# A change to a kernel

A Trainium2 kernel in raw Bass. Each change is traced through the code before it is run; then its result is given, and at the end why.

## The inputs

From the reference program:

~~~python
D_MODEL = 1024
BATCH = 1
SEQ = 256
DEPTH = 2
D_MIX = D_MODEL
HG_HEADS = 4
HG_DK = 64
HG_DV = 64
HG_QK = HG_HEADS * HG_DK
HG_W = HG_HEADS * HG_DV
GD_HEADS = 4
GD_DK = 128
GD_DV = 128
GD_QK = GD_HEADS * GD_DK
GD_W = GD_HEADS * GD_DV
RG_W = D_MIX - HG_W - GD_W
RG_BLOCKS = 4
RG_BD = RG_W // RG_BLOCKS
RG_C = 8.0
CONV_W = 4
D_FF = 2816
CHUNK = 64
EPS = 1e-6
SPLIT_SIZES = (HG_QK, HG_QK, HG_W, HG_W, GD_QK, GD_QK, GD_W, GD_W, GD_HEADS, GD_HEADS, RG_W, RG_W)
SPLIT_POINTS = tuple(int(p) for p in np.cumsum(SPLIT_SIZES)[:-1])
N_IN = int(sum(SPLIT_SIZES))
DEPTH_2 = 1
PLE_DIM = 256
RET_HEADS = 4
RET_QK_DIM = 256
RET_V_DIM = 512
RET_CHUNK = 128
RET_ROPE_BASE = 10000.0
DIL_GROUPS = ((128, 1), (512, 4), (2048, 16))
DIL_SLOTS = 8
DIL_HEAD_DIM = 64
DIL_BLOCK = 128
ROPE_THETA = 500000.0
ROPE_DIM = DIL_HEAD_DIM // 4
D_FF_2 = 4 * D_MODEL
RET_QK_W = RET_HEADS * RET_QK_DIM
RET_V_W = RET_HEADS * RET_V_DIM
DIL_HEADS = len(DIL_GROUPS) * DIL_SLOTS
def setup_inputs(seed=0):
    out = dict(first_inputs(seed))
    for name, value in second_inputs(seed + 1).items():
        if name != "x":
            out[name + "_2"] = value
    return out
def setup_inputs(seed=0):
    import zlib
    import numpy as np
    out = dict(_drawn_inputs(seed))
    spreads = {}
    factors = {'hg_norm_w': 4.696,
     'gd_norm_w': 3.373,
     'rg_br': 6.645,
     'rg_bi': 4.56,
     'norm_ffn2': 3.65,
     'b_gate_2': 8.0,
     'g_post_mix_2': 4.082,
     'g_pre_mlp_2': 12.963,
     'g_post_mlp_2': 19.656,
     'g_pre_ple_2': 33.549,
     'b_ple_gate_2': 64.0,
     'g_post_ple_2': 25.806}
    for name, (base, spread) in spreads.items():
        noise = np.random.default_rng([zlib.crc32(name.encode()), seed]).standard_normal(out[name].shape)
        drawn = base * np.exp(spread * noise) if base else spread * noise
        out[name] = jnp.asarray(drawn.astype(out[name].dtype))
    for name, factor in factors.items():
        out[name] = (out[name] * factor).astype(out[name].dtype)
    return out
~~~

## The kernel

This version passes the check below. Parts that the changes do not touch are left out, as marked.

~~~python
from contextlib import ExitStack
import numpy as np
import concourse.bass as bass
from concourse import mybir
ALU = mybir.AluOpType
ACT = mybir.ActivationFunctionType
AX = mybir.AxisListType
F32 = mybir.dt.float32
F32R = mybir.dt.float32r
I32 = mybir.dt.int32
P = 128
T = 256
# ... lines 13 to 18 left out
PANEL = KD * PC
# ... lines 20 to 29 left out
RAW_SLOTS, SPLIT_SLOTS, OP_SLOTS = 3, 2, 4
# ... lines 31 to 38 left out
NCOL = 0
# ... lines 40 to 92 left out
def build(nc, ap, out, stop_at=None):
    ctx = ExitStack()
    with ctx:
# ... lines 96 to 98 left out
        def sem(name):
            if name not in sems:
                sems[name] = ctx.enter_context(nc.semaphore(name))
            return sems[name]
        raw = sb("raw", [P, RAW_SLOTS, PANEL])
# ... lines 104 to 115 left out
        cols = sb("cols", [P, NCOL])
# ... lines 117 to 132 left out
        def c(name, i=0, n=1, rows=P):
            o = COL_AT[name] + i
            return cols[0:rows, o:o + n]
# ... lines 136 to 224 left out
        schedule, panels, ops = [], [], []
        bank_users = []
        n_col = n_act = n_dve = n_row = 0
        count = {"norm": 0, "fill": 0, "x": 0, "normed": 0, "group": 0, "turn": 0}
# ... lines 229 to 232 left out
        def panel(src, kt, ncols, kind, xop, ready, **more):
            nonlocal n_col, n_act, n_dve, n_row
            r = dict(p=len(panels), src=src, kt=kt, nc=ncols, kind=kind, xop=xop, ready=ready, **more)
            if kind != "row" and early[0]:
                n_scaled[0] += 1
                r.update(xop=g_op(early[1]["ops"]), ready=[], gained=count["fill"] if early[0] == EARLY else None, scaled=n_scaled[0],
                         norm=count["norm"], fill=early[1], half=EARLY - early[0])
# ... lines 240 to 255 left out
            panels.append(r)
            schedule.append(("panel", r))
            return r
        def wide(w, c0, ready, dst, between=None):
            nonlocal n_col, n_act
            for half in range(2):
                if half and between:
                    between()
                get = (lambda kk, half=half: u_op(4 * half + kk))
                r = dict(p=len(panels), src=w[:, 4 * half:4 * half + 4, c0:c0 + 2 * PC], kt=KD // 2, nc=2 * PC, kind="W",
                         xop=get, ready=ready, half=half, c=n_col, by="act", dst=dst)
                panels.append(r)
# ... lines 268 to 274 left out
        def resident(w, xop, ready, dst):
            nonlocal n_col, n_act
            r = dict(p=len(panels), src=kpn(w), kt=2, nc=D, kind="P", xop=xop, ready=ready, c=n_col, by="act", dst=dst,
# ... lines 278 to 283 left out
            panels.append(r)
            schedule.append(("panel", r))
            return r
        def step(name, **more):
            schedule.append((name, dict(panel=len(panels), nx=count["x"], op=len(ops), **more)))
        def g_op(n_ops):
            def get(kk):
                return tuple(gained_chunk(t, n_ops, kk // 2)[:, kk % 2, :] for t in (op_hi, op_lo))
            return get
        def u_op(kk):
            return u_hi[:, kk, :], u_lo[:, kk, :]
        def fill(**more):
            count["fill"] += 1
            early[0] = EARLY
            early[1] = dict(n=count["fill"], panel=len(panels), ops=len(ops), **more)
            return count["fill"]
        def norm_sum(src, next_="x_update", **more):
            count["norm"] += 1
            step("norm_sum", n=count["norm"], src=src, x=count["x"], group=count["group"], next=next_, fill=count["fill"], inside=0, c=n_col, **more)
            return count["norm"]
        def pre_norm(gain, at):
            step("gained", gain=gain, at=at, n=count["fill"] + 1)
            n = norm_sum("x", "fill", gain=gain, at=at)
            f = fill(norm=n, gain=gain, at=at)
            return f
        def x_update(kind, **more):
            count["x"] += 1
            step("x_update", kind=kind, group=count["group"], first=0, **more)
            if kind in ("half", "whole"):
# ... lines 313 to 320 left out
        def op_tiles(r):
            def get(kk):
                s = r["r"] % OP_SLOTS
                return op_hi[:, s, T * kk:T * kk + T], op_lo[:, s, T * kk:T * kk + T]
            return get
        def kpn(w):
            return w.rearrange("(k p) n -> p k n", p=P)
        def row_gemm_panel(w, i, r, first, last, base=None, woven=False, by_token=False):
            if r is not None:
                ready = [("op_ready", r["r"] + 1)]
                r["panel"] = len(panels)
                get = op_tiles(r)
            else:
                ready = base[0]
                get = (lambda kk, i=i: base[1](2 * i + kk))
            if first and acc_reader[0]:
                ready = ready + [acc_reader[0]]
            p = panel(kpn(w)[:, 2 * i:2 * i + 2, :], 2, D, "row", get, ready, first=first, last=last, woven=woven, by_token=by_token)
# ... lines 339 to 344 left out
        def ffn(layer, gain, gate, up, down):
# ... lines 346 to 370 left out
            x_update("half")
        def mixer(l):
# ... lines 373 to 418 left out
            for i in range(1, 7):
                step("gd_y", l=l, i=i)
                for half in range(2):
                    if n < 9 and (half == 0 or i <= 3):
                        step("hg_level", l=l, n=n, evac=e)
                        n += 1
                    if half == 0:
                        step("gd_z", l=l, i=i)
                    if n <= 9 and (half == 0 or i <= 3) and n + 2 < 8:
# ... lines 428 to 460 left out
        def second_block():
# ... lines 462 to 556 left out
            p_op["panel"] = len(panels)
# ... lines 558 to 563 left out
            for i in range(16):
# ... lines 565 to 573 left out
                r = operand(hid[:, len(ops) % 2, :], [("hid_ready", i + 1)] + [("panel_used", len(panels) + 1)] * (i == 0))
# ... lines 575 to 594 left out
        if stop_at in (None, "first", "mix2", "mlp2"):
            second_block()
        for i, (what, r) in enumerate(schedule):
            if what == "x_update":
                r["gained"] = next((w for w, _ in schedule[i + 1:] if w in ("gained", "norm_sum")), None) == "gained"
        n_inside, n_first, last_x, last_row = 0, 0, None, None
        for what, r in schedule:
            if what == "x_update":
                last_x = r
                if r["kind"] not in ("half", "whole") and r["gained"]:
                    n_first += 1
                    r["first"] = n_first
            if what == "norm_sum" and r["next"] == "fill" and r["n"] > 1:
                r["first"] = last_x["first"]
            if what == "panel" and r.get("gained") and r["norm"] > 1:
                r["by_chunk"] = True
                r["first_half"] = last_x["first"]
                if last_x["first"] and panels[r["p"] - 1]["kind"] != "P":
                    r["pair"] = panels[r["p"] + 1]
                    r["pair"]["paired"] = True
            if what == "norm_sum" and r["next"] == "x_update":
                n_inside += 1
                r["inside"] = n_inside
                if r["src"] != "gated":
                    last_row["sums"] = r
# ... lines 620 to 625 stand in the diff
            if b < 3:
                eng.wait_ge(sem(f"first_{part}"), 3 * p + b + 1)
            else:
                eng.wait_ge(sem(f"w_{part}_ready"), p + 1)
        def split_view(t, r):
            return t[:, r["p"] % SPLIT_SLOTS, 0:r["kt"] * r["nc"]]
        def col_bank(r):
            return bank[2] if r.get("in_dil") else colb[:, r["c"] % 3, :]
        def col_bank_free(eng, n):
            by, done = bank_users[n]
            eng.wait_ge(sem(f"{by}_evac"), done)
        def bank_done(eng, r, b):
            if b < 3:
                eng.wait_ge(sem("acc_bank"), 3 * (r["group"] - 1) + b + 1)
            else:
                eng.wait_ge(sem("panel_used"), r["panel"])
        def log1p(eng, link, o, e, s, q):
            link(eng.tensor_tensor(s, s, e, ALU.mult))
            link(eng.tensor_tensor(q, s, s, ALU.mult))
            link(eng.tensor_scalar(o, q, 2.0 / 17, 2.0 / 15, ALU.mult, ALU.add))
            for d in (13, 11, 9, 7, 5, 3, 1):
                link(eng.tensor_tensor(o, o, q, ALU.mult))
                link(eng.tensor_scalar(o, o, 2.0 / d, None, ALU.add))
            link(eng.tensor_tensor(o, o, s, ALU.mult))
        def angles(eng, link, ang, turns, o, part, shift_turns, shift):
            magic = 12582912.0
            tt, ts = eng.tensor_tensor, eng.tensor_scalar
            link(ts(turns, ang, 1.0 / (2 * np.pi), shift_turns, ALU.mult, ALU.add))
            link(ts(turns, turns, magic, None, ALU.add))
            link(ts(turns, turns, magic, None, ALU.subtract))
            c1, c2 = 6.28125, float(np.float32(2 * np.pi - 6.28125))
            c3 = float(2 * np.pi - 6.28125 - np.float64(np.float32(2 * np.pi - 6.28125)))
            link(ts(o, turns, -c1, None, ALU.mult))
            link(tt(o, o, ang, ALU.add))
            for c_ in (c2, c3):
                link(ts(part, turns, -c_, None, ALU.mult))
                link(tt(o, o, part, ALU.add))
            link(ts(o, o, shift, 3.1415925, ALU.add, ALU.min))
            return ts(o, o, -3.1415925, None, ALU.max)
# ... lines 665 to 688 stand in the diff
                        sp.dma_start(rg_w[:, :], ap["rg_w"]).then_inc(sem("rg_w_loaded"), 16)
                    if p >= RAW_SLOTS:
                        sp.wait_ge(sem("w_hi_ready"), p - RAW_SLOTS + 1)
                        sp.wait_ge(sem("w_lo_ready"), p - RAW_SLOTS + 1)
                    dst = raw[:, p % RAW_SLOTS, 0:r["kt"] * r["nc"]].rearrange("p (k n) -> p k n", k=r["kt"])
                    sp.dma_start(dst, r["src"]).then_inc(sem(f"raw_loaded{p % RAW_SLOTS}"), 16)
            for b in range(4):
                sp.wait_ge(sem("x_updated"), 4 * (n_x - 1) + b + 1)
                sp.dma_start(out[:, 2 * b:2 * b + 2, :], x[:, 2 * b:2 * b + 2, :]).then_inc(sem("stored"), 16)
            sp.wait_ge(sem("stored"), 64)
        @block.gpsimd
        def _(pool):
            chain = [0]
            tt, ts = pool.tensor_tensor, pool.tensor_scalar
            def link(ins):
                chain[0] += 1
                ins.then_inc(sem("pool_chain"), 1)
                pool.wait_ge(sem("pool_chain"), chain[0])
            def rg_scan(r):
                l = r["l"]
                ra, rbx = rt, r_ig[:, 2:4, :]
                pool.wait_ge(sem("rg_tc"), l + 1)
                link(tt(rbx, rbx, xc, ALU.mult))
                pool.wait_ge(sem("rg_rcp"), l + 1)
                link(tt(rbx, rbx, rrcp, ALU.mult))
                link(ts(ra, rt, -1.0, 1.0, ALU.mult, ALU.add))
# ... lines 715 to 759 left out
            for b in range(4):
                pool.wait_ge(sem(f"x_loaded{b}"), 16)
# ... lines 762 to 767 left out
        def _(pe):
            def mm(o, a, b, start=True, stop=True):
                return pe.matmul(o, a, b, start=start, stop=stop, skip_group_check=True)
            def row_part(r, part):
                wh = split_view(w_hi, r).rearrange("p (k n) -> p k n", k=r["kt"])
                wl = split_view(w_lo, r).rearrange("p (k n) -> p k n", k=r["kt"])
                op_ready = dict(r["ready"]).get("op_ready")
                if part == 1:
                    pe.wait_ge(sem("w_lo_ready"), r["p"] + 1)
                if part == 2 and op_ready:
                    pe.wait_ge(sem("op_ready"), op_ready)
                for kk in range(r["kt"]):
                    xh, xl = r["xop"](kk)
                    for i in range(4 if r["by_token"] else 0):
                        last = mm(bank[i], (xh, xh, xl)[part][:, P * (i // 2):P * (i // 2) + P],
                                  (wh, wl, wh)[part][:, kk, 2 * T * (i % 2):2 * T * (i % 2) + 2 * T],
                                  r["first"] and part == 0 and kk == 0, False)
                    for m in range(0 if r["by_token"] else KD):
                        last = mm(acc[:, T * m:T * m + T], (wh, wl, wh)[part][:, kk, P * m:P * m + P], (xh, xh, xl)[part],
                                  r["first"] and part == 0 and kk == 0 and m % 2 == 0, False)
                return last
            def col_part(r, part, b, stop=False):
                w = split_view((w_hi, w_hi, w_lo)[part], r).rearrange("p (k n) -> p k n", k=r["kt"])
                u_ready = dict(r["ready"]).get("u_ready")
                if r["p"] < 2:
                    if part != 1:
# ... lines 794 to 800 stand in the diff
                if u_ready and part < 2:
                    pe.wait_ge(sem(("u_hi_ready", "u_ready")[part]), u_ready - 3 + b)
                for kk in (2 * b, 2 * b + 1):
                    if r.get("gained") and part == 0:
                        if kk == 0 and r.get("first_half"):
                            pe.wait_ge(sem("g_first"), r["first_half"])
                        elif kk == 1 or kk % 2 == 0:
                            pe.wait_ge(sem("g_hi_ready"), 4 * (r["gained"] - 1) + b + 1)
                    xh, xl = r["xop"](kk)
                    xo = (xh, xl, xh)[part]
                    for m in range(max(r["nc"] // P, 1)):
                        o, m_ = col_bank(r)[:, T * m:T * m + T], slice(P * m, P * m + P)
                        pair = (w[:, kk, m_], xo) if r["kind"] == "A" else (xo[:, m_], w[:, kk, :])
                        last = mm(o, *pair, part == 0 and kk == 0 and m == 0, stop and kk == 2 * b + 1)
                return last
            def strips(o, n, b):
                pe.wait_ge(sem("sq_ready"), 4 * (n - 1) + b + 1)
                for kk in (2 * b, 2 * b + 1):
                    g = slice(32 * (kk % 4), 32 * (kk % 4) + 32)
                    last = mm(o[g, :], ones[:, 0:32], sq[:, kk, :], kk < 4, kk >= 2)
                return last
            def first_strips(b):
                pe.wait_ge(sem("sq_ready"), b + 1)
                for kk in (2 * b, 2 * b + 1):
                    g = slice(32 * (kk % 4), 32 * (kk % 4) + 32)
                    last = mm(aux[g, 0:T], ones[:, 0:32], sq[:, kk, :], kk < 4, kk >= 4)
                return last
            def gemm(r):
                p = r["p"]
                if r.get("in_dil"):
# ... lines 831 to 836 left out
                op_ready = ready.get("op_ready")
# ... lines 838 to 874 left out
                                xh, xl = r["xop"](kk)
                                for part in range(3):
                                    last = mm(o[:, T * m:T * m + T], (wh, wh, wl)[part][:, kk, 2 * P * i + P * m:2 * P * i + P * m + P],
                                              (xh, xl, xh)[part], m == 0 and kk == 0 and part == 0, kk == 1 and part == 2)
                        if i < 3:
                            last.then_inc(sem("p_bank"), 1)
                elif r["kind"] == "W":
                    for ms in ((0, 1),) if r["half"] == 0 else ((0,), (1,)):
                        for part in range(3):
                            if part == 2:
                                pe.wait_ge(sem("w_lo_ready"), p + 1)
                            for m in ms:
                                if r["half"] == 0 and part == 0:
                                    col_bank_free(pe, r["c"] + m - 3)
                                o, m_ = colb[:, (r["c"] + m) % 3, :], slice(P * m, P * m + P)
                                for kk in range(r["kt"]):
                                    xh, xl = r["xop"](kk)
                                    last = mm(o, (xh, xl, xh)[part][:, m_], (wh, wh, wl)[part][:, kk, :],
                                              r["half"] == 0 and part == 0 and kk == 0,
                                              r["half"] == 1 and part == 2 and kk == r["kt"] - 1)
                        if ms == (0,):
                            last.then_inc(sem("wide_first"), 1)
                elif p < 2:
                    for b in range(4):
                        for part in ((0, 1, 2), (0, 2, 1))[p]:
# ... lines 900 to 905 stand in the diff
                            col_part(r, 0, b)
                            col_part(r, 2, b)
                            if r.get("pair"):
                                if b == 0:
                                    col_bank_free(pe, r["pair"]["c"] - 3)
                                    pe.wait_ge(sem("w_hi_ready"), p + 2)
                                col_part(r["pair"], 0, b)
                        order = (1,)
                    elif r.get("paired"):
                        order = (1, 2)
                    else:
                        order = (0, 2, 1) if r.get("gained") or r.get("fresh") else (0, 1, 2)
                    for part in order:
                        for b in range(r["kt"] // 2):
                            last = col_part(r, part, b, part == order[-1] and b == r["kt"] // 2 - 1)
                last.then_inc(sem("panel_used"), 1)
                if p == 0:
                    first_strips(3).then_inc(sem("norm_parts"), 1)
                elif r.get("gained"):
                    parts(r)
            def acc_turn(r):
                pe.wait_ge(sem("cst_loaded"), 16)
                pe.wait_ge(sem("acc_out_act"), 2 * r["n"])
                pe.wait_ge(sem("acc_out_dve"), 2 * r["n"])
                for m in range(KD):
# ... lines 931 to 933 left out
            def parts(r):
                pe.wait_ge(sem("sq_ready"), 4 * r["norm"])
                if panels[r["p"] - 1]["kind"] == "P":
                    pe.wait_ge(sem("act_evac"), panels[r["p"] - 1]["n"])
# ... lines 938 to 941 left out
            def parts_sum(r):
                pe.wait_ge(sem("parts_copied"), r["fill"]["n"])
                mm(aux[:, T:2 * T], ones, rstd[:, :]).then_inc(sem("norm_summed"), 1)
# ... lines 945 to 948 left out
            def tail_sums(r):
# ... lines 950 to 967 left out
                if r["src"] != "gated" and panels[r["panel"]]["kind"] != "P":
                    keep_warm(r["c"], 8)
            def norm_sum(r):
                if r["next"] == "fill":
# ... lines 972 to 1212 left out
            def dil(r):
                gate = panels[r["panel"]]
# ... lines 1215 to 1260 left out
                        gate_part(2 * (p - 2))
                    values(2 * p + 1)
            def dil_end(r):
                pe.wait_ge(sem("dil_o"), 2)
                for t in range(4):
                    for j in range(NT):
                        last = pe.transpose(acc[:, T * t + P * j:T * t + P * j + P], do[:, j, P * t:P * t + P], ident)
                last.then_inc(sem("dil_o_turned"), 1)
            run = {"panel": gemm, "gate_copies": gate_copies, "acc_turn": acc_turn, "norm_sum": norm_sum, "gd_ss": gd_ss, "rg_gates": rg_gates,
                   "spread": spread, "gd_scores": gd_scores, "gd_x0": gd_x0, "gd_y": gd_y, "gd_z": gd_z,
                   "hg_level": hg_level, "hg_out": hg_out, "gd_chunks": gd_chunks, "gd_norm": gd_norm, "ret_scores": ret_scores,
                   "ret_values": ret_values, "ret_norm": ret_norm, "dil_turn": dil_turn, "dil_first": dil_first, "dil": dil,
                   "dil_end": dil_end}
            pe.wait_ge(sem("ones_set"), 1)
            for i in range(16):
                mm(colb[:, 2, 0:P], ones, ones)
            for what, r in schedule:
                if what in run:
                    run[what](r)
        @block.scalar
        def _(act):
            chain = [0]
            def link(ins):
                chain[0] += 1
                ins.then_inc(sem("act_chain"), 1)
# ... lines 1286 to 1299 stand in the diff
                while n_hi[0] <= min(p, n_panels - 1):
                    split_hi(panels[n_hi[0]])
                    n_hi[0] += 1
            def act_t_free(n):
                if n >= 2:
                    name, v = ops[n - 2]["ready"][0]
                    act.wait_ge(sem(name), v)
            n_wide = [0]
            def wide_out(r):
                if r["half"] == 0:
                    return
                n_wide[0] += 1
                if r.get("tok", 0) >= 2:
                    act.wait_ge(sem("dil_turned"), 2 * r["tok"] - 2)
                for m in range(NT):
                    if m == 0:
                        act.wait_ge(sem("wide_first"), n_wide[0])
                    else:
                        act.wait_ge(sem("panel_used"), r["p"] + 1)
                    act.activation(r["dst"][:, m, :], colb[:, (r["c"] + m) % 3, :], ACT.Copy).then_inc(sem("act_evac"), 1)
            def panel(r):
                if r.get("sums"):
# ... lines 1322 to 1331 stand in the diff
                if r["kind"] == "P":
                    for i in range(3):
                        act.wait_ge(sem("p_bank"), i + 1)
                        act.activation(r["dst"][:, 2 * i:2 * i + 2, :].rearrange("p a b -> p (a b)"),
                                       colb[:, (r["c"] + i) % 3, :], ACT.Copy).then_inc(sem("act_evac"), 1)
                    return
                if r["kind"] == "row" or r["by"] != "act":
                    return
                if r.get("scaled"):
                    act.wait_ge(sem("scaled"), r["scaled"])
                else:
                    if r.get("split_first"):
                        split_hi_to(r["p"] + 2)
                    act.wait_ge(sem("panel_used"), r["p"] + 1)
                src = col_bank(r)
                src2 = src.rearrange("p (a b) -> p a b", b=T)
                what = r["evac"]
                if what[0] == "silu_h":
                    act_t_free(what[1])
                    ins = act.activation(act_t[:, what[1] % 2, :], src, ACT.Silu)
                elif what[0] == "relu":
                    act_t_free(what[1])
                    ins = act.activation(act_t[:, what[1] % 2, :], src, ACT.Relu)
                elif what[0] == "tap":
                    act.activation(what[1], src2, ACT.Copy)
                    for t in range(2):
                        ins = act.activation(what[2][:, t, :], src2[:, t, :], ACT.Copy, scale=c("gd_conv_w", what[3] + t))
                elif what[0] == "gate_bias":
                    if what[4] is not None and what[4] >= 2:
                        act.wait_ge(sem("ya_gated"), what[4] - 1)
                    for m in range(2):
                        dst = what[1] if len(what[1].shape) == 3 else what[1].rearrange("p (a b) -> p a b", b=T)
                        ins = act.activation(dst[:, m, :], src2[:, m, :], ACT.Sigmoid, bias=c(what[2], what[3] + m))
                        if m == 0 and r.get("ple") == 3:
# ... lines 1366 to 1370 left out
                if what[0] == "relu":
                    split_hi_to(r["p"] + 2)
            def resident_end(r):
                act.wait_ge(sem("panel_used"), r["p"] + 1)
                act.activation(r["dst"][:, 6:8, :].rearrange("p a b -> p (a b)"), aux[:, :], ACT.Copy).then_inc(sem("act_evac"), 1)
# ... lines 1376 to 1380 left out
            def norm_sum(r):
                def chunk(b):
                    if r["x"] == 0:
                        act.wait_ge(sem(f"x_loaded{b}"), 16)
                        act.wait_ge(sem("cols_loaded"), 16)
                    else:
                        act.wait_ge(sem("x_updated"), 4 * (r["x"] - 1) + b + 1)
                def high(b):
                    if b == 0 and r.get("first"):
# ... lines 1390 to 1394 left out
                    for t in range(2):
                        ins = act.activation(gained_chunk(op_hi, r["op"], b)[:, t, :], x[:, 2 * b + t, :], ACT.Copy,
                                             scale=c(r["gain"], r["at"] + 2 * b + t))
                        if b == 0 and t == 0 and r.get("first"):
# ... lines 1399 to 1413 left out
                if r["inside"]:
                    pair = r["src"] != "gated" and panels[r["panel"]].get("pair")
                    for b in range(4):
                        if b == 3 and pair and r["src"] == "x":
                            split_hi_to(r["panel"] + 1)
                        if r["src"] != "gated":
                            square(b)
                    if r["src"] == "gated":
                        for t in range(2):
                            act.wait_ge(sem("gated_half"), t + 1)
                            act.activation(sq[:, 6 + t, :], gate_t[:, 6 + t, :], ACT.Square)\
                                .then_inc(sem(("sq_half", "sq_ready")[t]), 1)
                        ln_exp_tables()
                    if pair and r["src"] == "acc":
                        split_hi_to(r["panel"] + 1)
                    act.wait_ge(sem("norm_summed"), r["n"])
                    rstd_from(rstd[:, :], aux[:, 0:T], 1.0 / D).then_inc(sem("rstd_ready"), 1)
                    return
                if r["next"] != "fill":
                    for b in range(4):
                        square(b)
                    ln_exp_tables()
                    act.wait_ge(sem("norm_summed"), r["n"])
                    rstd_from(rstd[:, :], aux[:, 0:T], 1.0 / D).then_inc(sem("rstd_ready"), 1)
                    return
                if r["n"] == 1:
                    ln_exp_tables()
# ... lines 1441 to 1448 stand in the diff
                        resident_end(panels[r["panel"] - 1])
                    square(0)
                    for b in (1, 2, 3):
                        high(b)
                    split_hi_to(r["panel"] + 1)
                    for b in (1, 2, 3):
                        square(b)
                    ln_exp_tables()
# ... lines 1457 to 1462 stand in the diff
                b = r["i"]
                act.wait_ge(sem("gated_ready"), b + 1)
                act.activation(sq[:, 2 * b:2 * b + 2, :], gate_t[:, 2 * b:2 * b + 2, :], ACT.Square).then_inc(sem("sq_ready"), 1)
            def fill(r):
                for i in range(4):
                    act.wait_ge(sem("u32_ready"), 4 * (r["n"] - 1) + i + 1)
                    act.activation(u_hi[:, 2 * i:2 * i + 2, :], u32[:, 2 * i:2 * i + 2, :], ACT.Copy)\
                        .then_inc(sem("u_hi_ready"), 1)
            def acc_out_(r):
                act.wait_ge(sem("panel_used"), r["panel"])
                for i in (0, 1):
                    act.activation(staged[:, i, :], bank[i], ACT.Copy).then_inc(sem("acc_out_act"), 1)
            def op_hi_(r):
                r = r["r"]
                for name, v in r["ready"]:
                    act.wait_ge(sem(name), v)
                if r["r"] >= OP_SLOTS:
                    act.wait_ge(sem("panel_used"), ops[r["r"] - OP_SLOTS]["panel"] + 1)
                src = r["src"]
                if isinstance(src, tuple):
                    src = u32[:, 2 * src[1]:2 * src[1] + 2, :].rearrange("p a b -> p (a b)")
                act.activation(op_hi[:, r["r"] % OP_SLOTS, :], src, ACT.Copy).then_inc(sem("op_hi_ready"), 1)
            def setup(r):
                act.wait_ge(sem("setup_a"), 1)
                act.activation(small[0:8, 34:36], c("a_log_rows", 0, 2, 8), ACT.Exp)
# ... lines 1488 to 1588 left out
            def hg_out(r):
# ... lines 1590 to 1597 left out
                for n in range(3):
                    act.wait_ge(sem("gd_turned"), 3 * l + n + 1)
                    dst = vtok[:, n, :] if n < 2 else ktok.rearrange("p a b -> p (a b)")
                    act.activation(dst, aux[:, :], ACT.Copy).then_inc(sem("gd_tok"), 1)
            def gd_chunks(r):
# ... lines 1603 to 1608 left out
                split_hi_to(r["panel"] + 1)
# ... lines 1610 to 1643 left out
            def dil_turn(r):
                i = r["i"]
                act.wait_ge(sem("dil_turned"), i + 1)
                dst = (qt if i < 6 else kt_)[:, 2 * (i % 6):2 * (i % 6) + 2, :]
                act.activation(dst, (aux[:, :], bank[0])[i % 2].rearrange("p (a b) -> p a b", b=T), ACT.Copy)\
# ... lines 1649 to 1662 left out
            def dil(r):
# ... lines 1664 to 1669 left out
                for p in range(DIL_S // 2):
# ... lines 1671 to 1673 left out
                    if p == 3:
                        split_hi_to(r["panel"] + 1)
# ... lines 1676 to 1682 left out
            for what, r in schedule:
                if what in AHEAD + ("gate_rows", "gd_conv", "rg_gates", "hg_log"):
                    split_hi_to(r["panel"] + 1)
# ... lines 1686 to 1688 left out
        def _(dve):
            chain = [0]
            def link(ins):
                chain[0] += 1
                ins.then_inc(sem("dve_chain"), 1)
                dve.wait_ge(sem("dve_chain"), chain[0])
            normed = [0]
            tt, ts, stt = dve.tensor_tensor, dve.tensor_scalar, dve.scalar_tensor_tensor
            def first_lo(p, b):
                first_ready(dve, "hi", p, b)
                tt(chunk_of(split_view(w_lo, panels[p]), b), chunk_of(raw[:, p, :], b),
                   chunk_of(split_view(w_hi, panels[p]), b).bitcast(F32), ALU.subtract)\
                    .then_inc(sem("first_lo" if b < 3 else "w_lo_ready"), 1)
            def split_lo(r):
                p = r["p"]
                if p == 1:
                    for b in range(4):
                        first_lo(1, b)
                    return
                dve.wait_ge(sem("w_hi_ready"), p + 1)
                tt(split_view(w_lo, r), raw[:, p % RAW_SLOTS, 0:r["kt"] * r["nc"]],
                   split_view(w_hi, r).bitcast(F32), ALU.subtract).then_inc(sem("w_lo_ready"), 1)
            n_lo = [1]
            def split_lo_to(p, gained_too=False):
                while n_lo[0] <= min(p, n_panels - 1) and (gained_too or not panels[n_lo[0]].get("gained")):
                    split_lo(panels[n_lo[0]])
                    n_lo[0] += 1
# ... lines 1716 to 1723 stand in the diff
                if r.get("scaled"):
                    dve.wait_ge(sem("rstd_ready"), r["norm"])
                if r.get("scaled") or r["by"] == "dve":
                    dve.wait_ge(sem("panel_used"), r["p"] + 1)
                if r.get("scaled"):
                    s = src[:, 0:T * max(r["nc"] // P, 1)].rearrange("p (a t) -> p a t", t=T)
                    tt(s, s, bc(rstd[:, :], 1, r["nc"] // P), ALU.mult).then_inc(sem("scaled"), 1)
                    split_lo_to(r["p"] + 2)
                if r["by"] != "dve":
                    return
                if r.get("scaled"):
                    dve.wait_ge(sem("scaled"), r["scaled"])
                what = r["evac"]
                if what[0] == "h":
                    n = what[1]
                    dve.wait_ge(sem("act_evac"), what[2])
                    if n >= 2:
                        dve.wait_ge(sem("op_hi_ready"), n - 1)
                        dve.wait_ge(sem("op_ready"), n - 1)
                    tt(hid[:, n % 2, :], act_t[:, n % 2, :], src, ALU.mult).then_inc(sem("dve_evac"), 1)
                else:
                    dve.tensor_copy(what[1], src[0:what[3], 0:T]).then_inc(sem("dve_evac"), 1)
                    dve.wait_ge(sem("dve_evac"), r["n"])
            def relu2(r):
# ... lines 1748 to 1752 left out
                split_lo_to(r["panel"] + 1)
            def op_lo_(r):
                r = r["r"]
                dve.wait_ge(sem("op_hi_ready"), r["r"] + 1)
                src = r["src"]
                if isinstance(src, tuple):
                    src = u32[:, 2 * src[1]:2 * src[1] + 2, :].rearrange("p a b -> p (a b)")
                s = r["r"] % OP_SLOTS
                tt(op_lo[:, s, :], src, op_hi[:, s, :].bitcast(F32), ALU.subtract).then_inc(sem("op_ready"), 1)
            def g_lo_(r, b):
                dve.wait_ge(sem("g_hi_ready"), 4 * (r["n"] - 1) + b + 1)
                hi, lo = gained_chunk(op_hi, r["op"], b), gained_chunk(op_lo, r["op"], b)
                for t in range(2):
                    ins = stt(lo[:, t, :], x[:, 2 * b + t, :], c(r["gain"], r["at"] + 2 * b + t), hi[:, t, :].bitcast(F32),
                              ALU.mult, ALU.subtract)
                ins.then_inc(sem("gained"), 1)
            def gained(r):
                for b in range(4):
                    if r["nx"] == 0:
                        dve.wait_ge(sem(f"x_loaded{b}"), 16)
                        g_lo_(r, b)
                        first_lo(0, b)
                    else:
                        update[0](b)
                    if b == 0 and r["nx"]:
                        split_lo_to(r["panel"], True)
# ... lines 1779 to 1791 stand in the diff
                    tt(u_lo[:, s, :], u32[:, s, :], u_hi[:, s, :].bitcast(F32), ALU.subtract).then_inc(sem("u_ready"), 1)
            def acc_out_(r):
                dve.wait_ge(sem("panel_used"), r["panel"])
                for i in (2, 3):
                    dve.tensor_copy(staged[:, i, :], bank[i]).then_inc(sem("acc_out_dve"), 1)
            update = [None]
            def strips_copied(r):
                dve.wait_ge(sem("sum_parts"), r["inside"])
                ts(rstd[:, :], colb[:, (r["c"] + 2) % 3, 0:T], 1.0 / 32, None, ALU.mult).then_inc(sem("sum_copied"), 1)
            sums = [None]
            def norm_sum(r):
                sums[0] = r
                if r["inside"] and r["src"] == "x":
                    strips_copied(r)
            def x_update(r):
                at = normed[0]
                def part(i0, n):
                    s = slice(i0, i0 + n)
                    if r["kind"] == "final":
                        for i in range(i0, i0 + n):
                            ins = stt(x[:, i, :], x[:, i, :], c("norm_final", i), rstd[:, :], ALU.mult, ALU.mult)
                        return ins
                    link(tt(u32[:, s, :], u32[:, s, :], bc(rstd[:, :], 1, n), ALU.mult))
                    return tt(x[:, s, :], x[:, s, :], u32[:, s, :], ALU.add)
                def chunk(b):
                    s = slice(2 * b, 2 * b + 2)
                    if r["kind"] in ("half", "whole"):
                        bank_done(dve, r, b)
                        ins = stt(x[:, s, :], bank[b].rearrange("p (a t) -> p a t", t=T),
                                  0.5 if r["kind"] == "half" else 1.0, x[:, s, :], ALU.mult, ALU.add)
# ... lines 1822 to 1831 left out
                if r["kind"] == "post":
                    normed[0] += 4
                    for b in range(4):
# ... lines 1835 to 1840 left out
                        if b == 0 and r["gained"] and panels[r["panel"] - 1]["kind"] != "P":
                            split_lo_to(r["panel"], True)
                if r["kind"] == "final" and r["gained"]:
                    split_lo_to(r["panel"], True)
# ... lines 1845 to 1849 left out
                if r["kind"] not in ("half", "whole"):
# ... lines 1851 to 1912 left out
            def conv(done, dst, src, w, taps, b=None):
                for n, tap in enumerate(taps):
                    for t in range(2):
                        if n or b is None:
                            if n:
                                dve.wait_ge(sem("dve_chain"), chain[0] - (n < len(taps) - 1 or t == 0))
                            ins = stt(dst[:, t, :], src[:, t, tap:tap + T], w(tap, t), dst[:, t, :], ALU.mult, ALU.add)
                        else:
                            ins = ts(dst[:, t, :], src[:, t, 0:T], w(0, t), b(t), ALU.mult, ALU.add)
# ... lines 1922 to 1954 left out
            def gd_scores(r):
# ... lines 1956 to 1961 left out
                for j in range(NT):
# ... lines 1963 to 1968 left out
                    for dst, src in ((c4[lo], (lo, slice(0, 4), lo)), (c4[hi], (hi, slice(0, 4), hi)), (o4[lo], (lo, slice(0, 4), hi))):
                        ins = stt(dst, l4[src], -1.0, rb[src], ALU.mult, ALU.mult)
# ... lines 1971 to 2046 left out
            def hg_out(r):
                l = r["l"]
                hg_collect(l, 8)
                split_lo_to(r["woven"]["p"] + 1)
# ... lines 2051 to 2144 left out
            def dil(r):
# ... lines 2146 to 2159 left out
                split_lo_to(r["panel"] + 1)
# ... lines 2161 to 2217 left out
            dve.wait_ge(sem("cols_loaded"), 16)
            for what, r in schedule:
                if what in AHEAD:
                    split_lo_to(r["panel"] + 1)
                if what in run:
                    run[what](r)
def kernel(**inputs):
# ... lines 2225 to 2228 left out
    def columns(a, n):
# ... lines 2230 to 2234 left out
    tab = {n: columns(i[n], 0) for n, _ in COLS if n in i and n not in ("hg_norm_w",)}
# ... lines 2236 to 2244 left out
    data = {
        "x_t": i["x"][0].T.reshape(KD, P, T).transpose(1, 0, 2),
        "p_t": i["p_2"][0, 0].T.reshape(2, P, T).transpose(1, 0, 2),
        "columns": np.concatenate([tab[n] for n, _ in COLS], 1), "constants": cst, "decay": decay,
# ... lines 2249 to 2262 left out
~~~

## The check

Each version is built for the chip and then run in the instruction-level simulator with its race detector on. The run must end, and the outputs must be finite and agree with the reference within bounds. A version can fail by a data race, a semaphore race, a deadlock, NaN or inf, wrong values, a read of memory that it has not written, or a refusal by the build. The simulator fills memory that was never written with NaN and refuses most reads of bytes that still belong to an earlier tile.

## Change 1, to the kernel above

~~~diff
--- before.py
+++ after.py
@@ -620,6 +620,7 @@
             if what == "panel" and r["kind"] == "row" and r["last"]:
                 last_row = r
         n_x, n_panels = count["x"], len(panels)
+        FIRST_RAW = [("raw_loaded0", 16), ("raw_loaded2", 16), ("x_loaded0", 32), ("x_loaded1", 32)]
         def chunk_of(v, b):
             return v[:, 2 * PC * b:2 * PC * b + 2 * PC]
         def first_ready(eng, part, p, b):
@@ -665,24 +666,23 @@
         block = ctx.enter_context(nc.Block())
         @block.sync
         def _(sp):
-            def load_chunk(p, b):
-                sp.wait_ge(sem(f"x_loaded{b}"), 16 * p + 16)
-                dst = chunk_of(raw[:, p, :], b).rearrange("p (k n) -> p k n", k=2)
-                sp.dma_start(dst, panels[p]["src"][:, 2 * b:2 * b + 2, :]).then_inc(sem(f"x_loaded{b}"), 16)
-            for b in range(3):
+            def load_x(b):
                 sp.dma_start(x[:, 2 * b:2 * b + 2, :], ap["x_t"][:, 2 * b:2 * b + 2, :]).then_inc(sem(f"x_loaded{b}"), 16)
-                if b == 0:
-                    sp.dma_start(cols[:, :], ap["columns"]).then_inc(sem("cols_loaded"), 16)
-            load_chunk(0, 0)
-            sp.dma_start(x[:, 6:8, :], ap["x_t"][:, 6:8, :]).then_inc(sem("x_loaded3"), 16)
+            def load_quarter(b):
+                dst = chunk_of(raw[:, 0, :], b).rearrange("p (k n) -> p k n", k=2)
+                if b >= 2:
+                    sp.wait_ge(sem(f"x_loaded{b - 2}"), 16)
+                sp.dma_start(dst, panels[0]["src"][:, 2 * b:2 * b + 2, :]).then_inc(sem(FIRST_RAW[b][0]), 16)
+            load_x(0)
+            sp.dma_start(cols[:, :], ap["columns"]).then_inc(sem("cols_loaded"), 16)
+            load_quarter(0)
             for b in range(1, 4):
-                load_chunk(0, b)
-            for b in range(4):
-                load_chunk(1, b)
+                load_x(b)
+                load_quarter(b)
             for what, r in schedule:
                 if what == "panel":
                     p = r["p"]
-                    if p < 2:
+                    if p == 0:
                         continue
                     if p == RAW_SLOTS:
                         sp.dma_start(cst[:, :], ap["constants"]).then_inc(sem("cst_loaded"), 16)
@@ -794,7 +794,7 @@
                         first_ready(pe, ("hi", "", "lo")[part], r["p"], b)
                 elif part == 2 and b == 0:
                     pe.wait_ge(sem("w_lo_ready"), r["p"] + 1)
-                if part == 1 and b == 1 and r.get("half") == 1:
+                if part == 1 and b == 1 and r.get("half") == 1 and r["p"] > 1:
                     parts_sum(r)
                 if r.get("gained") and part == 1:
                     pe.wait_ge(sem("gained"), 4 * (r["gained"] - 1) + b + 1)
@@ -900,6 +900,8 @@
                             last = col_part(r, part, b, b == 3)
                         if p == 0 and b < 3:
                             first_strips(b)
+                        if p == 1 and b == 0:
+                            parts_sum(r)
                 else:
                     if r.get("by_chunk"):
                         for b in range(4):
@@ -1286,14 +1288,15 @@
                 act.wait_ge(sem("act_chain"), chain[0])
             def split_hi(r):
                 p = r["p"]
-                act.wait_ge(sem(f"raw_loaded{p % RAW_SLOTS}"), 16 * (p // RAW_SLOTS + (p % RAW_SLOTS >= 2)))
+                act.wait_ge(sem(f"raw_loaded{p % RAW_SLOTS}"), 16 * (p // RAW_SLOTS + 1 + (p % RAW_SLOTS == 2)))
                 if p >= SPLIT_SLOTS:
                     act.wait_ge(sem("panel_used"), p - SPLIT_SLOTS + 1)
                 act.activation(split_view(w_hi, r), raw[:, p % RAW_SLOTS, 0:r["kt"] * r["nc"]], ACT.Copy)\
                     .then_inc(sem("w_hi_ready"), 1)
             n_hi = [2]
             def first_hi(p, b):
-                act.wait_ge(sem(f"x_loaded{b}"), 16 * p + 32)
+                name, v = FIRST_RAW[b] if p == 0 else ("raw_loaded1", 16)
+                act.wait_ge(sem(name), v)
                 act.activation(chunk_of(split_view(w_hi, panels[p]), b), chunk_of(raw[:, p, :], b), ACT.Copy)\
                     .then_inc(sem("first_hi" if b < 3 else "w_hi_ready"), 1)
             def split_hi_to(p):
@@ -1322,10 +1325,11 @@
                     ln_exp_tables()
                 split_hi_to(r["p"] + 1)
                 if r.get("scaled"):
-                    split_hi_to(r["p"] + 2)
+                    if r["p"]:
+                        split_hi_to(r["p"] + 2)
                     if r["half"] == 0:
                         fill(r["fill"])
-                        split_hi_to(r["p"] + 3)
+                        split_hi_to(r["p"] + (3 if r["p"] else 2))
                 if r["kind"] == "W":
                     wide_out(r)
                     return
@@ -1441,8 +1445,8 @@
                     for b in range(4):
                         high(b)
                         first_hi(0, b)
-                    for b in range(4):
-                        first_hi(1, b)
+                    first_hi(1, 0)
+                    first_hi(1, 1)
                 else:
                     high(0)
                     if panels[r["panel"] - 1]["kind"] == "P":
@@ -1457,6 +1461,9 @@
                     split_hi_to(r["panel"] + 2)
                 act.wait_ge(sem("norm_parts"), r["fill"] + 1)
                 act.activation(rstd[:, :], aux[:, 0:T], ACT.Copy).then_inc(sem("parts_copied"), 1)
+                if r["n"] == 1:
+                    first_hi(1, 2)
+                    first_hi(1, 3)
                 act.wait_ge(sem("norm_summed"), r["n"])
                 rstd_from(rstd[:, :], aux[:, T:2 * T], 1.0 / (32 * D)).then_inc(sem("rstd_ready"), 1)
             def ple_square(r):
@@ -1716,8 +1723,9 @@
             def panel(r):
                 split_lo_to(r["p"] - 1 if r.get("woven") else r["p"] if r.get("next_later") else r["p"] + 1)
                 if r.get("scaled") and r["half"] == 0:
-                    split_lo_to(r["p"] + 2)
-                    fill(r["fill"])
+                    if r["p"]:
+                        split_lo_to(r["p"] + 2)
+                    fill(r["fill"], r["p"] == 0)
                 if r["kind"] in ("row", "W", "P"):
                     return
                 src = colb[:, r["c"] % 3, :]
@@ -1779,13 +1787,15 @@
                 if r["nx"]:
                     for b in range(4):
                         g_lo_(r, b)
-            def fill(r):
+            def fill(r, split=False):
                 dve.wait_ge(sem("rstd_ready"), r["norm"])
                 dve.wait_ge(sem("panel_used"), r["panel"])
                 for i in range(4):
                     for kk in (2 * i, 2 * i + 1):
                         ins = stt(u32[:, kk, :], x[:, kk, :], c(r["gain"], r["at"] + kk), rstd[:, :], ALU.mult, ALU.mult)
                     ins.then_inc(sem("u32_ready"), 1)
+                if split:
+                    split_lo_to(2)
                 for i in range(4):
                     dve.wait_ge(sem("u_hi_ready"), 4 * (r["n"] - 1) + i + 1)
                     s = slice(2 * i, 2 * i + 2)
~~~

### Trace

1. Hunks in order.
 - Line 620: adds `FIRST_RAW`, mapping panel 0's quarters to `raw_loaded0` 16, `raw_loaded2` 16, `x_loaded0` 32, `x_loaded1` 32.
 - SP: `load_chunk` goes; `load_x` and `load_quarter` come; panel 1 is now loaded whole by the schedule loop (`if p == 0: continue`). Touches `x`, `raw` slots 0 and 1, `raw_loaded0/1/2`, `x_loaded*`.
 - PE `col_part`: `parts_sum` at `half == 1` only for `p > 1`.
 - PE `gemm`: `parts_sum(r)` after b = 0 of panel 1. Touches `aux`, `parts_copied`, `norm_summed`.
 - ACT `split_hi`/`first_hi`: new counts for `raw_loaded*`.
 - ACT `panel`: for p = 0, `split_hi(2)` moves behind `fill`, and p + 3 becomes 2.
 - ACT `norm_sum`, two hunks: `first_hi(1,2)` and `first_hi(1,3)` move behind `parts_copied`.
 - DVE `panel` and `fill`: for p = 0, `split_lo_to(2)` moves into the middle of `fill`.

2. SP issue order, first trips: x0 (`x_loaded0`), `cols`, quarter 0 (`raw_loaded0`), x1 (`x_loaded1`), quarter 1 (`raw_loaded2`), x2, wait `x_loaded0` >= 16, quarter 2 (`x_loaded0`), x3, wait `x_loaded1` >= 16, quarter 3 (`x_loaded1`). The schedule then skips p = 0 and issues p = 1 (`raw_loaded1`) and p = 2 (`raw_loaded2`). `if p >= RAW_SLOTS` is false for 1 and 2, so neither waits. At p = 3 the `cst` and `rg_w` loads come first, then waits for `w_hi_ready` and `w_lo_ready` >= 1.

3. Totals per semaphore. `raw_loaded0`: quarter 0 gives 16, p = 3 gives 32; `split_hi(3)` waits 16*(1+1+0) = 32. `raw_loaded1`: p = 1 gives 16, p = 4 gives 32; `split_hi(4)` waits 32. `raw_loaded2`: quarter 1 gives 16, p = 2 gives 32, p = 5 gives 48; `split_hi(2)` waits 16*(0+1+1) = 32 and `split_hi(5)` 48. `x_loaded0` and `x_loaded1` end at 32. The totals agree, so no wait is unreachable from counting.

4. Which increments can meet each wait? For `x_loaded0` >= 16, quarter 2's increment cannot help, because `sp.wait_ge(sem(f"x_loaded{b - 2}"), 16)` stands before its issue. `x_loaded1` closes likewise with quarter 3. For `raw_loaded0` >= 16 the second incrementer is p = 3, issued after `w_hi_ready` >= 1, which ACT raises in `first_hi(0, 3)`, after `first_hi(0, 0)` has passed its wait. That closes too.

5. Same question for `raw_loaded2` >= 16, the wait of `first_hi(0, 1)`. The incrementers are quarter 1 and panel 2. Between them SP waits only for `x_loaded0` >= 16 and `x_loaded1` >= 16, which the x0 and x1 loads meet; both were issued before quarter 1, and neither proves that quarter 1 landed. Panel 2's DMA has no wait of its own. Both can therefore be in flight on one semaphore.

6. Could the shared queue order them? The Trainium skill's DMA page says completion is not FIFO per issuing engine, and that two in-flight DMAs on one semaphore can satisfy a wait with a mixture: engines finishing panel 2 early fill the count while quarter 1 is still landing. Then `first_hi(0, 1)` reads `raw[:, 0]` columns 2*PC to 4*PC before they arrive. ACT's other waits do not help: `first_hi(0, 0)` waits only for quarter 0, and `high(1)` is about x. DVE's `first_lo(0, 1)` gets the quarter only through `first_hi`. So the wait at 16 has two possible sources and nothing orders panel 2's increment behind it. The suspicion stands as a semaphore race. The removed `load_chunk` did put a wait before each reuse of `x_loaded{b}`.

7. Deadlock in the moved `parts_sum`? PE finishes panel 0 and raises `norm_parts` through `first_strips(3)`. ACT, after `first_hi(1,0)` and `(1,1)`, waits `norm_parts` >= 1, copies `aux[:, 0:T]` and raises `parts_copied`. PE in panel 1, b = 0, needs `first_hi` >= 4 and `first_lo` >= 4. DVE reaches `first_lo(1, 0)` through `split_lo_to(1)` in `panel(0)`, needing only the high half. PE then waits `parts_copied` >= 1, which is due without PE. ACT does `first_hi(1,2)` and `(1,3)`, then waits `norm_summed`, which comes from `parts_sum` without needing b = 1. No cycle. The copy out of `aux` precedes the sum's write to that bank by `parts_copied`, so no bank conflict there.

8. Deadlock in the reordered splits? DVE `fill` for p = 0 waits `rstd_ready` and writes four `u32` chunks, then `split_lo_to(2)` waits `w_hi_ready` >= 3. ACT's `fill` needs only `u32_ready`, already complete; then `split_hi_to(2)` waits `raw_loaded2` >= 32 and `panel_used` >= 1 and raises `w_hi_ready` to 3. DVE goes on to `u_lo`. No cycle. Slot 0 of `w_lo` is overwritten after `panel_used` >= 1, carried by `w_hi_ready`, which keeps the write behind panel 0's reads.

9. ACT's p + 3 case: for panel 0 the split of panel 3 is no longer tried; at panel 1 `split_hi_to(3)` runs under `if r["p"]` and waits `panel_used` >= 2, which does not depend on panel 0's evacuation by ACT in a circular way, since panel 0 precedes it. `parts_sum` still runs exactly once for fill 1: `col_part` excludes p = 1 and `gemm` adds it. DVE's skipped `split_lo_to(2)` is caught up inside `fill`. These close.

10. Operands: all new DMAs are SP copies into SBUF, and `first_hi(1, b)` reads slot 1 after `raw_loaded1` >= 16, the whole panel. No illegal engine or memory appears.

11. Weighing: the progress chain, counts and slots hold. The one fault is the reuse of `raw_loaded2` by quarter 1 and panel 2 without a wait between. It is structural, present on every schedule of the issue code, and met early, at `first_hi(0, 1)`. Stale data would follow from it, but the ambiguous wait is the nearer thing for a race detector to report. The forecast is a semaphore race; the remaining doubt is whether the detector takes the two DMAs of one queue as ordered.

Verdict before the run: it fails with a semaphore race (chance of passing: 10 in 100).

### Result

The version failed with a semaphore race.

~~~text
SemaphoreRace: SP (I-64) increments semaphore 104:raw_loaded2 from 16 to 32 and is not ordered after Activation (I-15919)'s wait for it >= 16, which can be met by SP (I-56) (incremented it to 16) and also by this update: on hardware the wait may pass after either.
~~~

## Trying a fix

Step 5 found it: SP (I-56) is quarter 1, SP (I-64) is panel 2, and Activation (I-15919) is `first_hi(0, 1)`. Increment 16 to 32 on `raw_loaded2` must follow quarter 1's 16, so SP needs that wait before issuing p = 2.

~~~diff
--- before.py
+++ after.py
@@ -685,4 +685,6 @@
                     if p == 0:
                         continue
+                    if p == 2:
+                        sp.wait_ge(sem("raw_loaded2"), 16)
                     if p == RAW_SLOTS:
                         sp.dma_start(cst[:, :], ap["constants"]).then_inc(sem("cst_loaded"), 16)
~~~

The new wait orders panel 2's increment after the one counted by `first_hi(0, 1)`. It rests on quarter 1's DMA alone, which needs no compute engine, so no cycle arises; totals of 16, 32 and 48 stay. `x_loaded0` and `x_loaded1` already have such waits, and panels 3 to 5 wait for the splits. The remaining risk is a second fault in the moved `parts_sum` or in left-out lines. Chance of passing: 87 in 100.

The patched version passed the check.

The pass confirms that a wait on quarter 1's own 16 before panel 2 is enough in the simulator; the patched version was not run on a chip. It cures the fault and gives up the overlap of quarter 1 with panel 2's load and, as SP issues in order, with the `cst` and `rg_w` loads issued behind it. "SP needs that wait" is too strong: a wait for `w_hi_ready` >= 1, which follows `first_hi(0, 1)` on ACT, would also order panel 2.

## Why change 1 failed

For a wait for at least a count, an increment that the wait did not count is safe when it is ordered after the wait, or after the increments that the wait counted. The Trainium skill's DMA page gives the reason: early engine completions of a second DMA can fill the count. On a chip, part of `raw[:, 0]` could be read stale. Before the change `raw_loaded2` carried no quarter, and panel 2 was its first load.

The trace in hindsight. Steps 5 and 6 decided it, and they hold. The result settles step 11's doubt: the checker does not take two DMAs as ordered merely because SP issues both. The patched version keeps the moved `parts_sum`, the split reordering and the new counts of steps 3 and 7 to 9, and it passed, so no deadlock arose from them in the simulator.

To carry over. When an early load borrows a semaphore that a later load also increments, and some wait counts the early load alone, check that the later DMA is issued only after the first count has been reached in full, or after the wait on it has passed; issue from the same engine does not order their increments.
